# A change to a kernel

A Trainium2 kernel in raw Bass. Each change is traced through the code before it is run; then its result is given, and at the end why.

## The inputs

From the reference program:

~~~python
D_MODEL = 1024
BATCH = 1
SEQ = 512
DEPTH = 2
GRID_W = 64
CTX_LEN = 256
N_MIXERS = 2
N_GLA_LAYERS = (DEPTH + 1) // 2
N_MLA_LAYERS = DEPTH // 2
EPS = 1e-6
GLA_HEADS = 4
GLA_DK = D_MODEL // 2 // GLA_HEADS
GLA_DV = D_MODEL // GLA_HEADS
GLA_GATE_RANK = 16
GLA_GATE_NORMALIZER = 16.0
GLA_CHUNK = 64
GLA_IN = 2 * GLA_HEADS * GLA_DK + 2 * GLA_HEADS * GLA_DV
MLA_HEADS = 8
MLA_NOPE = 128
MLA_ROPE = 64
MLA_QK = MLA_NOPE + MLA_ROPE
MLA_V = 128
MLA_Q_RANK = 384
MLA_KV_RANK = 256
MLA_DOWN = MLA_Q_RANK + MLA_KV_RANK + MLA_ROPE
ROPE_THETA = 10000.0
ROPE_FREQS = MLA_ROPE // 4
Q_BLOCK = 128
D_FF = 2816
CONV_W = 3
HEAD_DIM = 64
SWA_Q_HEADS = 8
SWA_KV_HEADS = 2
WINDOW = 128
BLOCK = 128
DIFF_HEADS = 4
DIFF_QK_DIM = 64
DIFF_V_DIM = 2 * DIFF_QK_DIM
D_FF_2 = ((8 * D_MODEL // 3 + 127) // 128) * 128
CONV_WIDTH = 3
NEG = -1e30
SWA_Q = SWA_Q_HEADS * HEAD_DIM
SWA_KV = SWA_KV_HEADS * HEAD_DIM
DIFF_Q = DIFF_HEADS * 2 * DIFF_QK_DIM
DIFF_V = DIFF_HEADS * DIFF_V_DIM
def setup_inputs(seed=0):
    out = dict(first_inputs(seed))
    for name, value in second_inputs(seed + 1).items():
        if name != "x":
            out[name + "_2"] = value
    return out
def setup_inputs(seed=0):
    import zlib
    import numpy as np
    out = dict(_drawn_inputs(seed))
    spreads = {}
    factors = {'gla_gate_b': 4.126,
     'gla_out_norm': 4.358,
     'mla_q_lora_norm': 8.0,
     'mla_kv_lora_norm': 3.168,
     'mla_q_norm': 8.0,
     'mla_k_norm': 8.0,
     'ffn_conv_b': 3.029,
     'qn_a_2': 8.0,
     'kn_a_2': 8.0,
     'sink_2': 8.0,
     'qn_b_2': 5.516,
     'kn_b_2': 5.922,
     'lk2_2': 4.175,
     'subln_2': 3.916,
     'g_ffn_2': 3.25,
     'conv_b_2': 4.673}
    for name, (base, spread) in spreads.items():
        noise = np.random.default_rng([zlib.crc32(name.encode()), seed]).standard_normal(out[name].shape)
        drawn = base * np.exp(spread * noise) if base else spread * noise
        out[name] = __import__('jax').numpy.asarray(drawn.astype(out[name].dtype))
    for name, factor in factors.items():
        out[name] = (out[name] * factor).astype(out[name].dtype)
    return out
~~~

## The kernel

This version passes the check below. Parts that the changes do not touch are left out, as marked.

~~~python
from contextlib import ExitStack
import numpy as np
import concourse.bass as bass
from concourse import mybir
F32 = mybir.dt.float32
F32R = mybir.dt.float32r
I32 = mybir.dt.int32
ALU = mybir.AluOpType
ACT = mybir.ActivationFunctionType
AX = mybir.AxisListType
P = 128
D = 1024
DT = D // P
NX, NC_ = 512, 256
NT = NX + NC_
# ... lines 16 to 19 left out
FIRST_RAW = 3
# ... lines 21 to 41 left out
C_ID, C_ONE, C_BLK, C_LAM, C_SEL, C_FIX = 0, 128, 256, 384, 390, 392
# ... lines 43 to 84 left out
        self.sems, self.n, self.passed = sems, {k: 0 for k in sems}, []
    def at(self, name, lag=0, on=None):
        v = self.n[name] - lag
        return (self.sems[on or name], v) if v > 0 else None
    def next(self, name, by=1):
        self.n[name] += by
        return self.at(name)
    def out(self, name, by=1):
        self.n[name] += by
        self.passed = [*self.passed[-1:], self.at(name)]
        return self.sems[name], by
# ... lines 96 to 202 left out
def mla_specs(QN0, QR0, MK0, MV0):
    s = [dict(kind="norm", latent="q", k=3, dmas=2, segs=ONLY_X, half=True, dim=64, gain="qn_rope",
              dst=QR0 + j * NX, rope=QR0 + j * NX) for j in range(4)]
    s += [dict(kind="norm", latent="q", k=3, dmas=1, segs=ONLY_X, half=False, dim=P, gain="qn_nope",
               dst=QN0 + h * NX) for h in range(8)]
    s += [dict(kind="norm", latent="kv", k=2, dmas=1, segs=ALL, half=False, dim=P, gain="kn_nope",
               dst=MK0 + h * NT) for h in range(8)]
    return s
def second_specs(QA0, KA0, VA0, QB0, KB0, VB0):
    def normed(dst, gain, dmas=1):
        return dict(kind="norm", k=8, dmas=dmas, segs=ONLY_X, half=True, dim=64, gain=gain, dst=dst, rope=dst)
    def turned(dst, pitch):
        return dict(kind="turn", k=8, dmas=1, segs=ONLY_X, dst=dst, pitch=pitch)
    s = [normed(QA0 + j * NX, "qn_a", 2) for j in range(4)]
    s += [normed(KA0, "kn_a"), turned(VA0, P)]
    s += [normed(QB0 + m * NX, "qn_b") for m in range(4)]
    s += [normed(KB0 + m * NX, "kn_b") for m in range(4)]
    s += [turned(VB0 + m * P, NX) for m in range(4)]
    return s
def build(nc, A, out):
    ctx = ExitStack()
    with ctx:
        def sb(name, shape, dt=F32):
            return ctx.enter_context(nc.sbuf_tensor(name, shape, dt))
# ... lines 227 to 240 stand in the diff
        CS = sb("silu_c", [P, 2 * DT + 30])
        ADA_IN = sb("modulation_weights", [P, 1024])
        ST = sb("row_stats", [P, 64])
        DEC = sb("chunk_decay", [P, 2, 7 * NCH])
        LAM = sb("lambdas", [P, 8])
        G1S = sb("ones_gate", [P, DT])
        VT = sb("vectors", [P, N_VEC])
# ... lines 248 to 269 left out
        PS = ctx.enter_context(nc.psum_tensor("psum", [P, 8, 512], F32))
# ... lines 271 to 324 left out
        def in_two(at, pitch, first, then):
            return lambda j: at + j * pitch if j < first else then + (j - first) * pitch
# ... lines 327 to 360 left out
        def halves(ap):
            return ap.rearrange("p (a b) -> p a b", a=2)
        RS = X[:, 0:2, NX:NT]
        SCALED = [ADA_IN[:, 0:NX], ADA_IN[:, NX:2 * NX]]
        QA0, KA0, VA0, QB0, KB0, VB0, PT2, E2 = 8192, 10240, 10752, 11264, 13312, 15360, 17408, 19456
        names = """setup_dma x_in0 x_in1 x_in2 x_in3 x_in4 x_in5 x_in6 x_in7 pc_dma w_in0 w_in1 w_in2 w_in3 w_in4 w_in5 ada_in0 ada_in1 ada_in2 ada_in3 ada_in4 ada_in5 ada_in6 ada_in7 rows_in rows_silu block_in0 block_in1 block_in2 block_in3 late_in0 late_in1 out_dma w2_dma
            vt_in ready act_own dve_own w_hi w_lo lin_done free_a free_v
            tr_done cs_made ada_done ada_turned rows_made mod_made res_sq sq_added sum_done rs_made t_made h_hi h_done
# ... lines 369 to 375 stand in the diff
            if kind == 1:
                return v_("conv_w", l * 132 + tap * 44 + part * FT + half * FH + i)
            return v_("conv_w2", l * 66 + tap * FT + half * FH + i)
        def bias_col(kind, l, part, half, i):
# ... lines 380 to 413 left out
        def turned(h, v):
# ... lines 415 to 442 left out
        MLA_ROPES, ROPES, ROPE_LAG = 5, 13, 4
        MLA_TAILS = 20
        KPE_TURNED = f_(8448, NX)
        ROTATED = [ADA_IN[:, 0:NX], ADA_IN[:, NX:2 * NX]]
# ... lines 447 to 452 stand in the diff
        def one_over_sums(q):
            return f_(E2 + (1 + q // 2) * 1024 + 6 * P + q % 2 * P, P)
        def band_step(n):
            return 2 * (n - BAND) if BAND <= n < 18 else None
        def window(q):
            return max(0, q - 1), min(3, q + 1) - max(0, q - 1) + 1
        block = ctx.enter_context(nc.Block())
        const, weights = A["const"], A["weights"]
        NFIX = [C_FIX + i * PC for i in range(4)]
# ... lines 462 to 512 left out
        def _(pool):
            C = Counts(sems)
            pool.dma_start(CF[:, :], const[:, 0:C_FIX]).then_inc(*C.out("setup_dma", 16))
            def swap_rows(to, dst, landed):
                for row in range(2):
                    pool.dma_start(to[row:P:2, :], AF[1 - row:P:2, dst:dst + NX]).then_inc(*C.out(landed, 16))
            def swap(dst, made, turned):
                pool.wait_ge(sems["tail_made"], made)
# ... lines 521 to 526 stand in the diff
                    pool.wait_ge(sems["mod_made"], FIRST + b - 1)
                pool.dma_start(ada_block(b), A["ada"][b]).then_inc(*C.out(f"late_in{b % 2}", 16))
            pool.wait_ge(sems["kpe_made"], 1)
            swap_rows(KPE_TURNED, KPE0, "kpe_in")
            specs = mla_specs(QN0, QR0, MK0, MV0)
            for n in range(4):
                swap(specs[n]["rope"], n + 1, n)
            specs = second_specs(QA0, KA0, VA0, QB0, KB0, VB0)
# ... lines 535 to 547 stand in the diff
                for t in tiles:
                    if inside is None:
                        pe.wait_ge(sems["w_lo"], t + 1)
                    wait(pe, C.at(free, lag=slots - 1) if freed is None else freed or None)
                    C.n[free] += 1
                n_k = ROWS[tiles[0]]
                for k in range(n_k):
# ... lines 555 to 557 left out
                    for t in tiles:
                        if inside is not None and k == 0:
                            pe.wait_ge(sems["w_lo"], t + 1)
                        for a, (w, x) in enumerate(((w_hi(t), hi), (w_hi(t), lo), (w_lo(t), hi))):
                            for s, m in pieces(segs):
                                last = mm(lin_at(t, segs, slots, upper)[:, s:s + m], w[:, c], x(k, s, m),
# ... lines 564 to 574 left out
            def norm_sum(segs, at=None):
                dst = at if at is not None else ffn_sum(C.n["lin_done"]) if segs is ALL else PS[:, 4, :]
                pe.wait_ge(*C.next("sq_added", 6))
                for s, n in pieces(segs):
                    mm(dst[:, s:s + n], ones, SQSUM[:, s:s + n], start=True, stop=False)
                pe.wait_ge(*C.next("res_sq", 8))
                for s, n in pieces(segs):
                    last = mm(dst[:, s:s + n], ones, T[:, 5, s:s + n], start=False, stop=True)
# ... lines 583 to 585 left out
            def modulation(k):
# ... lines 587 to 589 left out
                for a in range(DT):
                    j = a % 4
                    last = mm(PS[32 * j:32 * j + 32, 6 + k % 2, 0:256], CS[:, 2 * a:2 * a + 32], ada_weights(k)[:, a * 256:(a + 1) * 256],
                              start=(a < 4), stop=(a >= 4))
                last.then_inc(*C.out("ada_done"))
            def turn_modulation(k):
                pe.wait_ge(sems["rows_made"], k + 1)
                for v in range(2):
                    last = mm(PS[:, 6 + k % 2, 256 + 2 * v:258 + 2 * v], mod_rows(k)[:, v * P:(v + 1) * P], CF[:, C_SEL:C_SEL + 2],
# ... lines 599 to 601 left out
            def first_sum():
                for k in (0, 1, 2, 3, 7):
# ... lines 604 to 607 left out
                    for s, n in pieces(ALL):
                        last = mm(pair(0)[:, s:s + n], ones, FIRST_SQ[k][:, s:s + n], start=(k == 0), stop=(k == 7))
# ... lines 610 to 620 left out
            linear(3, ALL, hi, lo, "free_a", 4, progress("h_done", 8), inside=ahead_of)
            def values_tile(u, c):
                t = C.n["lin_done"]
                pe.wait_ge(sems["w_lo"], t + 1)
                for r in range(NTT):
                    if c == 0:
                        if u == 0 and r == 4:
                            pe.wait_ge(*C.at("free_a", lag=1))
                        if u == 1 and r == 0:
                            pe.wait_ge(*C.at("free_a"))
# ... lines 631 to 633 left out
                    for k in range(2):
                        w = slice(k * NX, (k + 1) * NX)
                        h, l = hi(2 * c + k)[:, rows], lo(2 * c + k)[:, rows]
                        mm(gla_value_bank(u, r), h, w_hi(t)[:, w], start=(c == 0 and k == 0), stop=False)
                        mm(gla_value_bank(u, r), l, w_hi(t)[:, w], start=False, stop=False)
                        last = mm(gla_value_bank(u, r), h, w_lo(t)[:, w], start=False, stop=(c == 3 and k == 1))
# ... lines 640 to 667 left out
            pe.wait_ge(*C.at("free_a"))
# ... lines 669 to 688 left out
                def at(d, t):
                    return PS[:, d, t * P:(t + 1) * P] if t < 4 else PS[:, 2, d * 256 + (t - 4) * P:d * 256 + (t - 3) * P]
# ... lines 691 to 707 left out
            for h in range(GH):
                first = C.n["upd"]
# ... lines 710 to 715 left out
                def carried(j):
                    for d in range(2):
                        t = GLA_ORDER[d][j]
                        pe.wait_ge(sems["upd"], first + 2 * (j - 1) + d + 1)
# ... lines 720 to 781 left out
            class Tail:
                def __init__(self):
                    self.n = 0
                def stage2(self, spec, behind):
                    par = self.n % 2
                    self.n += 1
                    pe.wait_ge(*C.at("free_a", lag=behind))
# ... lines 789 to 830 left out
            specs = mla_specs(QN0, QR0, MK0, MV0)
# ... lines 832 to 845 left out
            def value_row(i):
# ... lines 847 to 849 left out
                if i < 4:
                    pe.wait_ge(*C.at("free_a", lag=int(i < 2)))
# ... lines 852 to 854 left out
                for k in range(2):
                    w = slice(k * NX, (k + 1) * NX)
                    rows_hi, rows_lo = r_(a + k * NT, P), r_(a + 1536 + k * NT, P)
                    mm(value_bank(i), rows_hi, w_hi(t)[:, w], start=(k == 0), stop=False)
                    mm(value_bank(i), rows_lo, w_hi(t)[:, w], start=False, stop=False)
                    last = mm(value_bank(i), rows_hi, w_lo(t)[:, w], start=False, stop=(k == 1))
# ... lines 861 to 864 left out
            pipeline(specs, lin, first_values)
            VM = AF[:, MV0:MV0 + 6 * D].rearrange("p (t v) -> p t v", v=D)
            first = C.n["nm_made"]
            def block_of(n):
                return 2 * (n // 8) + n % 2, n // 2 % 4
            def plain(n):
                h, q = block_of(n)
                if n >= 2:
                    pe.wait_ge(sems["e_made"], n - 1)
                for a, m in ((0, NX), (NX, NC_)):
                    mm(flat(2 + n % 2)[:, a:a + m], f_(QN0 + h * NX + q * P, P), f_(MK0 + h * NT + a, m), start=True, stop=False)
            def rotated(p):
                for a, m in ((0, NX), (NX, NC_)):
                    for n in (2 * p, 2 * p + 1):
                        h, q = block_of(n)
                        rows = slice(64 * (n % 2), 64 * (n % 2) + 64)
                        last = mm(flat(2 + n % 2)[:, a:a + m], AF[rows, QR0 + h // 2 * NX + q * P:QR0 + h // 2 * NX + (q + 1) * P],
                                  AF[rows, KPE0 + a:KPE0 + a + m], start=False, stop=True)
                last.then_inc(*C.out("sc_done"))
            def turn(n):
                pe.wait_ge(sems["p_made"], n + 1)
                if n:
                    pe.wait_ge(sems["pt_made"], n)
                for t in range(6):
                    last = pe.transpose(flat(0)[:, t * P:(t + 1) * P], E1[n % 4][:, t * P:(t + 1) * P], ident)
                last.then_inc(*C.out("tp_done"))
            def values(n):
                h, q = block_of(n)
                pe.wait_ge(sems["pt_made"], n + 1)
                if q == 0 and h >= 2:
                    pe.wait_ge(sems["y_done"], h - 1)
                for t in range(6):
                    last = mm(PS[:, 2 + h % 2, q * P:(q + 1) * P], VM[:, t, h * P:(h + 1) * P], PT1[n % 4][:, t * P:(t + 1) * P],
                              start=(t == 0), stop=(t == 5))
                if q == 3:
                    last.then_inc(*C.out("pv_done"))
# ... lines 901 to 922 left out
            for name in ("nm_made", "e_made", "p_made", "pt_made"):
                C.n[name] += 32
            residual(ONLY_X, hi_of(NX), lo_of(NX), progress("y_done", 8), 2, 4)
            ffn(ONLY_X)
            specs = second_specs(QA0, KA0, VA0, QB0, KB0, VB0)
# ... lines 928 to 930 left out
            for l in range(2):
                def sums():
                    norm_sum(ONLY_X)
                    pe.wait_ge(*C.next("lam_in"))
                    mm(PS[:, 5, 0:2], ones, ST[:, 32:34], start=True, stop=True).then_inc(*C.out("lam_sum"))
                first, t0 = C.n["free_a"], C.n["lin_done"]
                tails, turns, normed = C.n["tail_sum"], MLA_ROPES + ROPES * l, MLA_NORMS + 13 * l
                base, fed = C.n["nm_made"], C.n["y_done"]
                def taken_from(n):
                    if specs[n]["kind"] == "norm":
                        pe.wait_ge(sems["tail_rs"], normed + sum(s["kind"] == "norm" for s in specs[:n + 1]))
# ... lines 942 to 953 stand in the diff
                def scores(n):
                    if n >= 16:
                        return
                    j, q = n // 4, n % 4
# ... lines 958 to 961 left out
                    else:
                        pe.wait_ge(sems["nm_made"], base + n)
                    for hf in range(2):
                        last = mm(PS[:, 4 + hf, 0:n_k * P],
# ... lines 966 to 968 left out
                def turn(n):
# ... lines 970 to 973 left out
                    pe.wait_ge(sems["e_made" if n < SCALED_AFTER else "p_made"], base + n + 1)
                    if n:
                        pe.wait_ge(sems["pt_made"], base + n)
                    if 2 <= n <= SCALED_AFTER + 1:
                        pe.wait_ge(sems["factor_made"], SCALED_AFTER * l + n - 1)
                    for hf in range(2):
                        for t in range(n_k):
                            a = E2 + q * 1024 + hf * n_k * P + t * P
                            last = pe.transpose(PS[:, 6 + hf, t * P:(t + 1) * P], f_(a, P), ident)
                    if 1 <= n <= SCALED_AFTER:
                        pe.wait_ge(sems["p_made"], base + n)
                        last = pe.transpose(PS[:, 6, 3 * P:4 * P], one_over_sums((n - 1) % 4), ident)
                    last.then_inc(*C.out("tp_done"))
                def values(n):
# ... lines 988 to 991 left out
                    pe.wait_ge(sems["pt_made"], base + n + 1)
                    if q == 0 and j:
                        pe.wait_ge(sems["y_scaled"], 3 * l + j)
                    for t in range(n_k):
                        for hf in range(2):
                            a = PT2 + (q % 2) * 1024 + hf * n_k * P + t * P
                            last = mm(PS[64 * hf:64 * hf + 64, 2, q * P:(q + 1) * P],
                                      f_(VA0 + (lo_k + t) * P + 64 * hf, 64), f_(a, P), start=(t == 0), stop=(t == n_k - 1))
                    last.then_inc(*C.out("pv_done"))
                wide = base + 16
                def wide_scores(n):
# ... lines 1003 to 1005 left out
                    if n == 0:
                        pe.wait_ge(sems["nm_made"], wide)
                    elif n == 1:
                        pe.wait_ge(sems["pt_made"], wide)
                    else:
                        pe.wait_ge(sems["e_made"], wide + n - 1)
                    for c in range(2):
                        last = mm(PS[:, 4 + 2 * (n % 2) + c, :],
# ... lines 1014 to 1016 left out
                def between(n):
                    p = band_step(n)
                    def at(k):
                        if n == 0 and k == 3:
                            sums()
                        if p is not None:
                            if k == 0:
                                scores(p)
                            if k == 2:
                                turn(p - 1)
                            if k == 4:
                                values(p - 2)
# ... lines 1029 to 1035 stand in the diff
                        if p is not None:
                            if k == 6:
                                turn(p)
                            if k == 7:
                                values(p - 1)
                    return at
                ready = progress("raw_done", 8)
                for n in range(18):
                    linear(1, ONLY_X, raw_hi, raw_lo, "free_a", 2, ready if n == 0 else None, between(n), t0)
                for name in ("nm_made", "e_made", "p_made", "pt_made"):
                    C.n[name] += 16
                base = C.n["nm_made"]
                def turn(n):
                    pe.wait_ge(sems["p_made"], base + n + 1)
                    if n:
                        pe.wait_ge(sems["pt_made"], base + n)
                    else:
                        taken_from(17)
                    for t in range(4):
                        last = pe.transpose(PS[:, 0, t * P:(t + 1) * P], f_(E2 + n % 4 * 1024 + t * P, P), ident)
                    last.then_inc(*C.out("tp_done"))
                def values(n):
                    j, q = n // 4, n % 4
                    pe.wait_ge(sems["pt_made"], base + n + 1)
                    if j and (j < 3 or q == 0):
                        pe.wait_ge(*C.at("sub_rs"))
                    elif j == 0:
                        pe.wait_ge(sems["y_done"], fed + 4)
                    rows = slice(q * P, (q + 1) * P) if j == 3 else slice(0, NX)
                    for t in range(4):
                        last = mm(PS[:, 2, rows], VB[:, t, j * P:(j + 1) * P], PTB[:, t, rows], start=(t == 0), stop=(t == 3))
                    if q == 3:
                        last.then_inc(*C.out("pv_done"))
                def square_sum(j):
                    pe.wait_ge(*C.next("od_made"))
                    C.n["sub_rs"] += 1
                    mm(PS[:, 0 if j == 3 else 2, :], ones, T[:, 1, 0:NX], start=True, stop=True).then_inc(*C.out("sum_done"))
# ... lines 1073 to 1088 left out
                ready = progress("y_done", 4)
# ... lines 1090 to 1092 left out
                after = C.n["lin_done"]
                def last_block(k, t):
                    if k == 0 and t == after:
                        values(15)
                    if k == 0 and t == after + 2:
                        square_sum(3)
                for name in ("nm_made", "e_made", "p_made", "pt_made"):
                    C.n[name] += 16
                residual(ONLY_X, lambda k, a, n: hi2(k + 4, a, n), lambda k, a, n: lo2(k + 4, a, n), progress("y_done", 4), 3, 4, inside=last_block)
                ffn(ONLY_X, True)
        @block.scalar
        def _(act):
            C = Counts(sems)
            eps = CF[:, C_LAM + 5:C_LAM + 6]
            def step(out_, in_, func, signal, after=None, **kw):
                wait(act, after or C.before_last())
                act.activation(out_, in_, func, **kw).then_inc(*C.out(signal))
            def load_set(which):
                act.add_instruction(mybir.InstLoadActFuncSet(name=nc.get_next_instruction_name(), act_func_set_id=which))
            def inverse_root(dst, src, dim, signal):
                step(dst, src, ACT.Ln, "act_own", scale=1.0 / dim, bias=eps)
                step(dst, dst, ACT.Exp, signal, after=C.at("act_own"), scale=-0.5)
            def split_to(last):
                while C.n["w_hi"] <= min(last, N_TILES - 1):
                    t = C.n["w_hi"]
                    act.wait_ge(sems[f"w_in{t % N_IN}"], 16 * (t // N_IN + 1))
                    step(w_hi(t), raw(t), ACT.Copy, "w_hi")
            def ahead():
                t = C.n["lin_done"]
                C.n["lin_done"] += 1
                split_to(t + 2)
                if C.n["w_hi"] == t + 3 and t + 3 < N_TILES and FREED[t + 3] < t:
                    split_to(t + 3)
                return t
            def norm(segs, shift, dim=D, splits=((2, 2),)):
# ... lines 1128 to 1142 left out
            def up_norm(segs, shift):
# ... lines 1144 to 1148 left out
                for k in range(DT):
                    act.wait_ge(*C.next("t_made"))
                    for s in segs:
                        to = wide_of(0)(k, s[0], seg_n(s)) if segs is ALL else hi_of(NX)(k, s[0], seg_n(s))
                        step(to, T[:, (0, 1, 3)[k % 3], s[0]:s[1]], ACT.Identity,
                             "h_hi" if s is segs[-1] else "act_own", bias=shift(k, s))
                    if k in (2, 5, 7):
                        split_to(t + {2: 3, 5: 4, 7: 5}[k])
            def factor():
                load_set(LN_EXP_SET)
                act.wait_ge(*C.next("sum_done"))
                inverse_root(RS, halves(PS[:, 4, :]), D, "rs_made")
            def raw_high(m, segs, rows):
                for s in segs:
                    step(rows["part"](m, 0, s), X[:, m, s[0]:s[1]], ACT.Identity,
                         "act_own" if rows["shift"] or s is not segs[-1] else "raw_hi", scale=rows["gain"](m, s), bias=v_("zero"))
                if rows["shift"]:
                    step(rows["shift"](m, 0), rows["mod"](m), ACT.Copy, "raw_hi")
            def residual(segs, squares, rows=None):
                nt, added = width(segs), C.n["sq_added"]
                for m in range(8):
# ... lines 1170 to 1172 left out
                    else:
                        ahead()
# ... lines 1175 to 1191 left out
            def ffn_up(kind, l, half, segs):
                nt = width(segs)
                for i in range(FH):
                    raw = kind == 2
                    for part in range(2):
                        t = ahead()
# ... lines 1198 to 1201 left out
                        if kind == 1 or part == 0:
# ... lines 1203 to 1205 left out
                            elif half == 0 and 2 * i + part < FIRST_RAW:
# ... lines 1207 to 1210 left out
                                for s in segs:
                                    of = raw_shift(2 * i + part)
                                    step(src[:, s[0]:s[1]], src[:, s[0]:s[1]], ACT.Identity, "act_own",
# ... lines 1214 to 1216 left out
                            step(T[:, part, 0:nt], src, ACT.Identity, "u_made",
                                 after=C.at("act_own") if half == 0 and 2 * i + part < FIRST_RAW and kind == 1 else None,
# ... lines 1219 to 1225 left out
                    step(r_(act_row(i, nt), nt), T[:, 3, 0:nt], ACT.Copy, "act_hi")
# ... lines 1227 to 1244 left out
            def mod_shift(l, kind):
                base = l * 96 + (0 if kind == 0 else 24) * 2
                return lambda k, s: MOD[:, base + 2 * k + (0 if s is SEG_X else 1):base + 2 * k + (0 if s is SEG_X else 1) + 1]
            split_to(0)
            act.wait_ge(*C.next("setup_dma", 16))
            norm(ALL, mod_shift(0, 0), splits=((-1, 1), (0, 2), (5, 3)))
            load_set(SILU_SET)
            def softplus(h):
                act.wait_ge(*C.next("z_done", 2))
                to = [log_gate(h, d) for d in range(2)]
                for d in range(2):
                    step(to[d], work(d), ACT.Abs, "act_own")
                for d in range(2):
                    step(to[d], to[d], ACT.Exp, "act_own", scale=-1.0)
# ... lines 1259 to 1275 left out
            for m in range(25):
                t = ahead()
                if 9 <= m <= 16:
                    for r in range(NTT if m in (12, 16) else 0):
                        act.wait_ge(*(C.next("tr_done") if r < NTT - 1 else C.at("lin_done")))
                        step(f_(V0 + r * D + (m - 9) // 4 * NX, NX), gla_value_bank((m - 9) // 4, r), ACT.Copy, "vt_done")
# ... lines 1282 to 1286 left out
                if m == 0:
                    step(f_(Z1_0, NT), src, ACT.Identity, "free_a", bias=v_("gate_one"))
                elif m <= 8:
                    step(f_(QK0 + (m - 1) * NT, NT), src, ACT.Copy, "free_a")
                else:
                    step(f_(R0 + (m - 17) * NT, NT), src, ACT.Silu, "free_a")
# ... lines 1293 to 1309 left out
            def keys_turned(h):
                act.wait_ge(*C.next("kt_done"))
                for d in range(2):
                    step(gla_tile(h, 4 + d), work(d), ACT.Copy, "kt_made")
            def high(h):
                for v in range(2):
                    act.wait_ge(*C.next("gated"))
                    step(r_(y_tile(h, v), NT), GATED[v], ACT.Copy, "h_hi")
            def taken(h):
                act.wait_ge(*C.next("o_done"))
                for n in range(2):
                    step(T[:, 4 + n, :], PSF[:, n * NT:(n + 1) * NT], ACT.Copy, "o_taken")
            def squared_out():
                for t in range(NTT):
                    scrap = (SQSUM, T[:, 3])[t % 2][:, 512:768]
                    step(scrap, normed_piece(t), ACT.Square, "sq_made", after=C.at("o_taken") if t == 0 else None,
                         accum_out=ST[:, t:t + 1])
            def normed():
                step(ST[:, 8:8 + NTT], ST[:, 0:NTT], ACT.Ln, "act_own", after=C.at("sq_made"), scale=1.0 / 256, bias=eps)
                step(ST[:, 8:8 + NTT], ST[:, 8:8 + NTT], ACT.Exp, "act_own", after=C.at("act_own"), scale=-0.5)
                for t in range(NTT):
                    step(normed_piece(t), normed_piece(t), ACT.Identity, "on_made", after=C.at("act_own") if t == 0 else None,
# ... lines 1332 to 1370 left out
            def pipeline(specs, slots, latents):
                for n in range(len(specs) + 1):
# ... lines 1373 to 1385 left out
                    if n >= 1:
                        par, sp_ = (n - 1) % 2, specs[n - 1]
                        C.n["tail_sum"] += 1
                        if sp_["kind"] == "norm":
# ... lines 1390 to 1396 left out
            def squares(m):
                n_t, nt, base, _, _ = LATENTS[m]
                wait(act, C.at("free_a"))
# ... lines 1400 to 1404 left out
            def latent_high(m):
                n_t, nt, _, _, dst = LATENTS[m]
                for t in range(n_t):
                    act.wait_ge(*C.next("t_made"))
                    if m:
                        step(thirds(r_(dst + t * nt, nt)), KV_BUFS[t], ACT.Copy, "h_hi")
                    else:
                        step(r_(dst + t * nt, nt), T[:, 3 if t % 2 == 0 else 5, 0:nt], ACT.Copy, "h_hi")
            def latents(n):
# ... lines 1414 to 1419 left out
                if n == 20:
                    ahead()
                    value_row(0)
            def value_row(i):
                act.wait_ge(*value_ready(i))
                step(value_rows(i), value_bank(i), ACT.Copy, "v_even")
            for m in range(6):
                ahead()
                act.wait_ge(*C.next("down_taken"))
                segs = ONLY_X if m < 3 else ALL
                for s in segs:
                    part = down_latent(m)[:, s[0]:s[1]]
                    step(part, part, ACT.Identity, "free_a" if s is segs[-1] else "act_own",
# ... lines 1433 to 1443 left out
            def exps(n):
                b = n % 2
                act.wait_ge(*C.next("nm_made"))
                step(E1[n % 4], flat(2 + b), ACT.Exp, "e_made", scale=SC,
                     bias=ST[:, 16 * b + 1:16 * b + 2], accum_out=ST[:, 16 * b + 2:16 * b + 3])
            def turned(n):
                act.wait_ge(*C.next("tp_done"))
                step(PT1[n % 4], flat(0), ACT.Copy, "pt_made")
            def outputs(h):
                act.wait_ge(*C.next("pv_done"))
                step(r_(h * NX, NX), PS[:, 2 + h % 2, :], ACT.Copy, "y_hi")
            value_row(2)
            value_row(4)
            ahead()
# ... lines 1458 to 1462 left out
            for p in range(18):
                for s in (2 * p, 2 * p + 1):
                    if 2 <= s < 32:
                        exps(s)
                    if 2 <= s < 34:
                        turned(s - 2)
# ... lines 1469 to 1472 left out
            specs = second_specs(QA0, KA0, VA0, QB0, KB0, VB0)
            SC = 0.125
            for l in range(2):
# ... lines 1476 to 1478 left out
                ahead()
                tails, summed = C.n["tail_made"], C.n["tail_sum"]
                def squared(n):
                    act.wait_ge(*C.next("raw_scaled"))
# ... lines 1483 to 1488 stand in the diff
                    act.wait_ge(sems["tail_sum"], summed + n + 1)
                    if n >= 2:
                        act.wait_ge(sems["tail_made"], tails + n - 1)
                    inverse_root(T[:, 4 + n % 2, 0:NX], PS[:, 0, :], 64, "tail_rs")
                def exps(n):
# ... lines 1494 to 1496 left out
                    act.wait_ge(*C.next("nm_made"))
                    for hf in range(2):
                        e = f_(E2 + q * 1024 + hf * w, w)
                        step(e, e, ACT.Exp, "act_own", scale=-1.0, bias=ST[:, 16 * q + 4 + hf:16 * q + 5 + hf],
                             accum_out=ST[:, 16 * q + 8 + hf:16 * q + 9 + hf])
                    step(ST[:, 16 * q + 10:16 * q + 12], ST[:, 16 * q + 6:16 * q + 8], ACT.Exp, "e_made")
                def turned(n):
# ... lines 1504 to 1506 left out
                    act.wait_ge(*C.next("tp_done"))
                    step(f_(PT2 + n % 2 * 1024, 2 * w).rearrange("p (h k) -> p h k", h=2), PS[:, 6:8, 0:w], ACT.Copy, "pt_made")
                C.n["pv_done"] += SCALED_AFTER
                def factor_copied(n):
# ... lines 1511 to 1513 left out
                    if q == 0 and j >= 2:
                        act.wait_ge(sems["y_scaled"], 3 * l + j - 1)
                    step(FACTOR[j % 2][:, q * P:(q + 1) * P], PS[:, 6, 3 * P:4 * P], ACT.Copy, "factor_made")
                def outputs(j):
                    if j < 3:
                        act.wait_ge(*C.next("y_scaled"))
                        step(halves(r_(j * NX, NX)), NORMED, ACT.Copy, "y_hi")
                    else:
                        act.wait_ge(*C.next("pv_done", 4))
                        step(r_(j * NX, NX), PS[:, 2, :], ACT.Copy, "y_hi")
                def wide_exps(n):
                    q = n % 4
                    act.wait_ge(*C.next("nm_made"))
                    for c in range(2):
                        step(f_(E2 + q * 1024 + c * NX, NX), PS[:, 4 + 2 * (n % 2) + c, :], ACT.Exp,
                             "e_made" if c else "act_own", scale=SC, bias=ST[:, 16 * q + 4 + c:16 * q + 5 + c],
                             accum_out=ST[:, 16 * q + 8 + c:16 * q + 9 + c])
# ... lines 1531 to 1539 stand in the diff
                        factor_copied(p - 2)
                        tail_root(n - 1)
                    if p is not None:
                        turned(p)
                        exps(p + 1)
# ... lines 1545 to 1553 left out
                def turned(n):
                    act.wait_ge(*C.next("tp_done"))
                    step(PTB[:, :, n % 4 * P:(n % 4 + 1) * P], PS[:, 0, :].rearrange("p (t q) -> p t q", q=P),
                         ACT.Copy, "pt_made")
                def taken(j):
                    act.wait_ge(*C.next("pv_done"))
                    if j == 3:
                        step(T[:, 1, 0:NX], PS[:, 2, :], ACT.Square, "od_made")
                    step(T[:, 0, 0:NX], PS[:, 2, :], ACT.Copy, "act_own")
                    if j < 3:
                        step(T[:, 1, 0:NX], PS[:, 2, :], ACT.Square, "od_made")
# ... lines 1565 to 1567 left out
                def outputs(j):
                    act.wait_ge(*C.next("t_made"))
                    step(r_(j * NX + 4 * NX, NX), T[:, 3, 0:NX], ACT.Copy, "y_hi")
                for n in range(16):
                    if n % 2 == 0:
                        ahead()
                        C.n["free_v"] += 1
                    turned(n)
# ... lines 1576 to 1589 left out
        def _(dve):
            C = Counts(sems)
            def step(op, signal, *args, after=None, **kw):
                wait(dve, after or C.before_last())
                op(*args, **kw).then_inc(*C.out(signal))
            tt, stt, ts, cp = dve.tensor_tensor, dve.scalar_tensor_tensor, dve.tensor_scalar, dve.tensor_copy
            def split_to(last):
                while C.n["w_lo"] <= min(last, N_TILES - 1):
                    t = C.n["w_lo"]
                    dve.wait_ge(sems["w_hi"], t + 1)
                    step(tt, "w_lo", w_lo(t), raw(t), w_hi(t).bitcast(F32), ALU.subtract)
            def ahead():
                t = C.n["lin_done"]
                C.n["lin_done"] += 1
                split_to(t + 2)
                return t
            def up_norm(segs, gain, shift):
# ... lines 1607 to 1614 left out
                def taken(j):
# ... lines 1616 to 1618 left out
                    step(tt, "up_taken", halves(raw_taken_to(segs, j)), halves(src[:, 0:nt]), halves(T[:, 2, 0:nt]), ALU.mult)
                scaled(0)
                for k in range(DT):
# ... lines 1622 to 1624 left out
                    for s in segs:
                        hi, lo = [wide_of(n)(k, s[0], seg_n(s)) if segs is ALL else (hi_of, lo_of)[n](NX)(k, s[0], seg_n(s)) for n in range(2)]
                        step(stt, "h_done" if s is segs[-1] else "dve_own", lo,
                             T[:, (0, 1, 3)[k % 3], s[0]:s[1]], shift(k, s), hi.bitcast(F32), ALU.add, ALU.subtract)
# ... lines 1629 to 1855 left out
            def masked(h, fill):
# ... lines 1857 to 1873 left out
                halves = [T[:, d, :].rearrange("p (a n) -> p a n", a=2) for d in range(2)]
# ... lines 1875 to 2046 left out
            def probs(n):
                b = n % 2
                dve.wait_ge(*C.next("e_made"))
                step(dve.reciprocal, "dve_own", ST[:, 16 * b + 3:16 * b + 4], ST[:, 16 * b + 2:16 * b + 3])
                step(ts, "p_made", E1[n % 4], E1[n % 4], ST[:, 16 * b + 3:16 * b + 4], None, ALU.mult, after=C.at("dve_own"))
            def low(h):
                dve.wait_ge(*C.next("y_hi"))
# ... lines 2054 to 2079 left out
            specs = second_specs(QA0, KA0, VA0, QB0, KB0, VB0)
# ... lines 2081 to 2084 left out
            for l in range(2):
# ... lines 2086 to 2107 left out
                def probs(n):
                    e, s, w, _ = stats(n)
                    dve.wait_ge(*C.next("e_made"))
# ... lines 2111 to 2116 left out
                    step(tt, "p_made", e, e, ST[:, s + 12:s + 14].rearrange("p (h o) -> p h o", o=1).broadcast_to([P, 2, w]), ALU.mult,
                         after=C.at("dve_own"))
                def values_scaled(j):
                    dve.wait_ge(*C.next("factor_made", 4))
                    dve.wait_ge(*C.next("pv_done", 4))
                    step(tt, "y_scaled", NORMED, halves(PS[:, 2, :]), halves(FACTOR[j % 2]), ALU.mult)
                def low(j):
                    dve.wait_ge(*C.next("y_hi"))
# ... lines 2125 to 2127 left out
                def scaled(n):
                    dve.wait_ge(sems["lin_done"], t0 + n + 1)
                    step(tt, "raw_scaled", halves(T[:, 2 + n % 2, 0:NX]), halves(lin_at(t0 + n, ONLY_X, 2, t0)), RS, ALU.mult,
                         after=C.at("tail_made") if n >= 2 else None)
# ... lines 2132 to 2146 left out
                def wide_probs(n):
                    s = 16 * (n % 4)
                    e = [f_(E2 + n % 4 * 1024 + c * NX, NX) for c in range(2)]
                    dve.wait_ge(*C.next("e_made"))
# ... lines 2151 to 2192 left out
                def low(j):
                    dve.wait_ge(*C.next("y_hi"))
# ... lines 2195 to 2233 left out
~~~

## The check

Each version is built for the chip and then run in the instruction-level simulator with its race detector on. The run must end, and the outputs must be finite and agree with the reference within bounds. A version can fail by a data race, a semaphore race, a deadlock, NaN or inf, wrong values, a read of memory that it has not written, or a refusal by the build. The simulator fills memory that was never written with NaN and refuses most reads of bytes that still belong to an earlier tile.

## Change 1, to the kernel above

~~~diff
--- before.py
+++ after.py
@@ -227,14 +227,16 @@
         as_loaded = ExitStack()
         AF = as_loaded.enter_context(nc.sbuf_tensor("arena", [P, ARENA], F32))
         RAW = as_loaded.enter_context(nc.sbuf_tensor("w_raw", [P, RING], F32))
+        T = as_loaded.enter_context(nc.sbuf_tensor("temps", [P, 6, NT], F32))
+        CF = as_loaded.enter_context(nc.sbuf_tensor("fixed_constants", [P, C_FIX], F32))
         as_loaded.close()
         AR = sb("arena_r", [P, ARENA], F32R)
         WL = sb("w_lo", [P, RING], F32R)
+        TR = sb("temps_r", [P, 6, NT], F32R)
+        CR = sb("fixed_r", [P, C_FIX], F32R)
         WH = sb("w_hi", [P, RING], F32R)
         X = sb("X", [P, DT, NT])
-        T = sb("temps", [P, 6, NT])
         SQSUM = sb("square_sum", [P, NT])
-        CF = sb("fixed_constants", [P, C_FIX])
         CP = sb("phase_constants", [P, PC])
         MOD = sb("modulation", [P, 2 * 48 * 2])
         GAIN = sb("norm_gains", [P, 64])
@@ -369,7 +371,7 @@
             vt_done z_shared z_done z_taken l_made b_made exps_made ends_made ks_made lk_made qk_made q2_made kt_done kt_made sc_done mt_made
             state_done upd o_done o_taken sq_made on_made ot_done ot_taken gated u_made silu_made prod_made act_hi act_ready
             tail_sum tail_rs tail_made rot_in0 rot_in1 kpe_in rope_made down_taken key_taken v_done v_even v_odd up_taken lat_sq lat_sum kpe_squared cn_done kpe_made
-            nm_made e_made p_made tp_done pt_made pv_done factor_made y_scaled y_hi y_done od_made
+            tail_hi tail_lo nm_made e_made p_made tp_done pt_made pv_done factor_made y_scaled y_hi y_done od_made
             lam_in lam_sum lam_exp sub_rs zero_made raw_hi raw_done raw_scaled dve_gate""".split()
         sems = {n: ctx.enter_context(nc.semaphore(n)) for n in names}
         def conv_col(kind, l, tap, part, half, i):
@@ -447,6 +449,10 @@
         PT1 = [AF[:, PT0 + i * NT:PT0 + (i + 1) * NT] for i in range(4)]
         PTB = AF[:, PT2:PT2 + 2048].rearrange("p (t q) -> p t q", q=NX)
         BAND = 9
+        def square_high(n):
+            return TR[:, 2 * (n % 2):2 * (n % 2) + 2, NX:NT]
+        def square_low(n):
+            return TR[:, n % 2, 0:NX]
         SCALED_AFTER = 12
         NORMED = X[:, 2:4, NX:NT]
         FACTOR = [f_(E2 + q * 1024 + NX, NX) for q in (0, 3)]
@@ -521,6 +527,10 @@
                 if turned >= 2:
                     pool.wait_ge(sems["rope_made"], turned)
                 swap_rows(ROTATED[turned % 2], dst, f"rot_in{turned % 2}")
+            def low_square(n):
+                pool.wait_ge(*C.next("tail_hi"))
+                pool.tensor_tensor(halves(square_low(n)), halves(T[:, n % 2, 0:NX]), square_high(n).bitcast(F32),
+                                   ALU.subtract).then_inc(*C.out("tail_lo"))
             pool.wait_ge(sems["lin_done"], FFN_T[0] + 2)
             for b in range(MIX_BLOCKS, MIX_BLOCKS + FFN_BLOCKS):
                 if b >= MIX_BLOCKS + 2:
@@ -535,13 +545,16 @@
             for l in range(2):
                 turned = 4 + ROPES * l
                 for n in range(18):
-                    if specs[n].get("rope") is not None:
-                        swap(specs[n]["rope"], MLA_TAILS + 18 * l + n + 1, turned)
+                    if specs[n]["kind"] == "norm":
+                        low_square(n)
+                    if n and specs[n - 1].get("rope") is not None:
+                        swap(specs[n - 1]["rope"], MLA_TAILS + 18 * l + n, turned)
                         turned += 1
         @block.tensor
         def _(pe):
             C = Counts(sems)
             ident, ones, blk = CF[:, C_ID:C_ID + P], CF[:, C_ONE:C_ONE + P], CF[:, C_BLK:C_BLK + P]
+            blk_r = CR[:, C_BLK:C_BLK + P]
             mm = pe.matmul
             def linear(n, segs, hi, lo, free, slots, ready=None, between=None, upper=0, inside=None, freed=None):
                 tiles = range(C.n["lin_done"], C.n["lin_done"] + n)
@@ -942,12 +955,14 @@
                     else:
                         pe.wait_ge(sems["tail_made"], tails + n + 1)
                 def tail(n):
-                    pe.wait_ge(sems["free_a"], first + n + 1)
                     if n:
                         taken_from(n - 1)
                     if specs[n]["kind"] == "norm":
-                        last = mm(PS[:, 0, :], blk, T[:, n % 2, 0:NX], start=True, stop=True)
+                        pe.wait_ge(*C.next("tail_lo"))
+                        mm(halves(PS[:, 0, :]), blk_r, square_high(n), start=True, stop=False)
+                        last = mm(PS[:, 0, :], blk_r, square_low(n), start=False, stop=True)
                     else:
+                        pe.wait_ge(sems["free_a"], first + n + 1)
                         for t in range(4):
                             last = pe.transpose(PS[:, 0, t * P:(t + 1) * P], T[:, n % 2, t * P:(t + 1) * P], ident)
                     last.then_inc(*C.out("tail_sum"))
@@ -1029,7 +1044,7 @@
                                 scores(p + 1)
                         if n == 17 and k == 3:
                             wide_scores(0)
-                        if n and k == (3 if p is None else 5):
+                        if n and k == (6 if p is None else 5):
                             tail(n - 1)
                         if n == 17 and k == 6:
                             wide_scores(1)
@@ -1483,6 +1498,8 @@
                     if n >= 2:
                         act.wait_ge(sems["tail_sum"], summed + n - 1)
                     step(T[:, n % 2, 0:NX], T[:, 2 + n % 2, 0:NX], ACT.Square if specs[n]["kind"] == "norm" else ACT.Copy, "free_a")
+                    if specs[n]["kind"] == "norm":
+                        step(square_high(n), halves(T[:, n % 2, 0:NX]), ACT.Copy, "tail_hi", after=C.at("free_a"))
                 def tail_root(n):
                     if specs[n]["kind"] != "norm":
                         return
@@ -1531,9 +1548,9 @@
                 for n in range(1, 18):
                     squared(n - 1)
                     p = band_step(n)
+                    ahead()
                     if p is None:
                         tail_root(n - 1)
-                    ahead()
                     if p is not None:
                         turned(p - 1)
                         exps(p)
~~~

### Trace

1. Hunks in order.
 - Allocation: T and CF move into `as_loaded`; TR and CR (F32R) are allocated after AR and WL.
 - Names: semaphores `tail_hi` and `tail_lo`.
 - `square_high(n)` is TR rows 2(n%2) and 2(n%2)+1, columns 512:768. `square_low(n)` is TR row n%2, columns 0:512.
 - Pool: `low_square(n)` is added, and the swap loop now handles spec n-1.
 - PE: `blk_r`. A norm tail becomes two F32R matmuls into bank 0 and waits on `tail_lo`; `free_a` is kept only for turn tails.
 - PE: the tail moves from k=3 to k=6 where no band step exists.
 - ACT: a second Copy in `squared`. `ahead()` goes before `tail_root`.

2. Do the aliases coincide? The first stack opens AF, RAW, T, CF and closes. Then AR, WL, TR, CR open with shapes [P,ARENA], [P,RING], [P,6,NT], [P,C_FIX], all 4-byte, the same sizes in the same order. TR therefore lies on T and CR on CF. T and CF lose their old places, so the total does not grow. Using T after its stack closes follows the form of AF and RAW.

3. Who writes the bytes under the new names?
 - TR is written by ACT (`square_high`) and Pool (`square_low`) before PE reads it.
 - CR is written by no instruction under that name. Its bytes come from `pool.dma_start(CF[:, :], const[:, 0:C_FIX])`, long before the second blocks, so the memory is not unwritten.
 - The contents of blk are not printed. With `inverse_root(..., 64, ...)` dividing by 64, the block must be ones, which lose nothing in a rounded format.
 - Whether the builder objects to an F32R operand whose bytes arrived through an F32 name is not shown; the Trainium skill does not say. It stays a risk.

4. Operand legality.
 - Pool: `pool.tensor_tensor(halves(square_low(n)), halves(T[:, n % 2, 0:NX]), square_high(n).bitcast(F32), ALU.subtract)`. All three are [P,2,256] and in SBUF. The Trainium skill's GPSIMD reference forbids only PSUM here. The output covers exactly the bytes of in0, element on element, and each core stays on its own 16 partitions, so the in-place form is sound.
 - PE: both operands are F32R. The first moving operand is [P,2,256] into `halves(PS[:, 0, :])`, the second [P,512]. Each output is 512 fp32, one bank. `start=True` comes first, then `start=False, stop=True` over the same columns, so the second adds to the first. The sum is blk·hi + blk·lo, which is the square to about twice the rounded precision. Values hold.

5. Order within one norm tail, n=0.
 - ACT writes the square into T[:,0,0:512] and increments `free_a`. The Copy to `square_high(0)` has `after=C.at("free_a")`, so it waits for the completed square, then increments `tail_hi`.
 - Pool waits `C.next("tail_hi")`=1, overwrites T row 0 and increments `tail_lo`. ACT's read of row 0 has completed by then.
 - PE waits `C.next("tail_lo")`=1 and reads both parts. `tail_lo` implies `tail_hi`, which implies `free_a`, so dropping the direct wait loses nothing.
 - Bank 0: for n ≥ 1, `taken_from(n - 1)` still waits for ACT or DVE to have read it.

6. Reuse, n=2 (middle), and the counts.
 - Before rewriting T row 0, ACT waits `tail_sum >= summed + 1`, which is tail(0) complete on PE. The same wait covers `square_high(2)`, rows 0:2 columns 512:768, and Pool's accesses through `tail_lo`.
 - Odd n uses high rows 2:4, columns 512:768. `scaled` writes T[:,2+n%2,0:NX] and `tail_root` T[:,4+n%2,0:NX], both columns below 512. No overlap.
 - The norms per l are n=0..4 and 6..13, which is 13. `tail_hi` and `tail_lo` rise by 13 per l, and each consumer's `next` runs under the same `kind == "norm"` test. n=5 and 14..17 skip on all three engines.
 - For l=1, n=0, the last old reader of these high rows is tail 12 of l=0. ACT has since waited on `tail_sum` for later tails, so this closes. The earlier full-width users of T, in the first layers, lie behind many cross-engine waits, though their lines are partly left out.

7. Pool's swap order. Iteration n issues low(n), then swap(n-1) waiting on `MLA_TAILS + 18 * l + n`. The old value for spec m was m+1, and with m=n-1 this is the same. The last rope is spec 13, taken at n=14, so none is lost. `turned` still rises once per rope.

8. Could Pool's in-order queue close a cycle? swap(n-1) waits on `rope_made` for two ropes back, rope(n-3), and low(n+1) stands behind it.
 - The cycle exists only if DVE needs tail(n+1) before rope(n-3). The DVE lines that place the ropes are left out.
 - `ROPE_LAG` is 4, and the last rope spec 13 plus 4 is 17. Placed so, rope(n-3) falls in iteration n+1, which needs at most tail(n), fed by low(n), ahead of swap(n-1). No cycle.
 - Trip n=3: low(3), then swap(2) waits for rope(0), at DVE iteration 4, which needs at most tail(3). That is met.
 - Trip n=14: no low; swap(13) waits for rope(11), at iteration 15; no low follows in this l.
 - The skipped n=5 only loosens the distances.
 - The reverse cycle, DVE needing swap(n-1) before scaled(n), would need a lag of one or less.

9. The moved PE tail and ACT `ahead()`.
 - For n<9, ACT does `squared(n - 1)`, then `ahead()`, then `tail_root(n - 1)`. PE in linear n at k=6 waits `tail_lo` for n-1, whose source `squared(n - 1)` precedes `ahead()`. `taken_from(n - 2)` needs `tail_root(n - 2)` from the previous iteration, or DVE's taking of a turn.
 - So PE finishes linear n without ACT leaving `ahead()`, and a weight slot freed by tile t can still arrive. `split_to(t + 3)` requires `FREED[t + 3] < t`, whose tile is done.
 - At n≥9 the tail stays at k=5 and `ahead()` already stood before `turned`.
 - k=6 does not collide with `wide_scores(1)`, which is at n=17, where p=16.

10. Neighbours and names. The added ACT Copy sits between a square and the next step, which waits through `before_last`. `halves` is defined in `build` and visible to Pool and PE; the printed DVE list named `halves` is local to one helper. The two extra semaphores leave the list below the 256 on the core, of which some are reserved.

11. Weighing. No printed line gives an unordered access, an unmatched count or a wrong sum. The riskiest access is Pool's in-place overwrite of T row n%2, closed by `pool.wait_ge(*C.next("tail_hi"))` before it and `pe.wait_ge(*C.next("tail_lo"))` after it. Remaining doubts are the unseen rope placement on DVE (a hang) and the builder's view of CR (a refusal). The forecast is that this version should pass.

Verdict before the run: it passes the check (chance of passing: 77 in 100).

### Result

The version read memory that it had not written, or went out of bounds.

~~~text
RuntimeError: Attempt to read data for sbuf tensor fixed_r (id: 13) accessed memory that's potentially conflicting with
  - fixed_constants (line 231, 
~~~

## Trying a fix

The message refuses a read of `fixed_r` (id 13), because its bytes conflict with `fixed_constants`; line 231 is that tensor's allocation, and the text is cut there. The change lays `CR` on `CF`, but only `pool.dma_start(CF[:, :], ...)` fills the bytes. A norm `tail` then reads `blk_r` from `CR`, a name nothing has written. Step 3 noted this, but took the DMA under `CF` as enough and feared only the builder. `TR` differs: `square_high` and `square_low` are both written under it before PE reads. The repair needs a write of the block under `CR`, after the last reads of `blk` and before the first norm tail of the second mixer. An ACT copy in place before the layer loop supplies it without space, and a new semaphore orders PE behind it.

~~~diff
--- before.py
+++ after.py
@@ -372,5 +372,5 @@
             state_done upd o_done o_taken sq_made on_made ot_done ot_taken gated u_made silu_made prod_made act_hi act_ready
             tail_sum tail_rs tail_made rot_in0 rot_in1 kpe_in rope_made down_taken key_taken v_done v_even v_odd up_taken lat_sq lat_sum kpe_squared cn_done kpe_made
-            tail_hi tail_lo nm_made e_made p_made tp_done pt_made pv_done factor_made y_scaled y_hi y_done od_made
+            blk_made tail_hi tail_lo nm_made e_made p_made tp_done pt_made pv_done factor_made y_scaled y_hi y_done od_made
             lam_in lam_sum lam_exp sub_rs zero_made raw_hi raw_done raw_scaled dve_gate""".split()
         sems = {n: ctx.enter_context(nc.semaphore(n)) for n in names}
@@ -960,4 +960,5 @@
                     if specs[n]["kind"] == "norm":
                         pe.wait_ge(*C.next("tail_lo"))
+                        pe.wait_ge(sems["blk_made"], 1)
                         mm(halves(PS[:, 0, :]), blk_r, square_high(n), start=True, stop=False)
                         last = mm(PS[:, 0, :], blk_r, square_low(n), start=False, stop=True)
@@ -1488,4 +1489,5 @@
             specs = second_specs(QA0, KA0, VA0, QB0, KB0, VB0)
             SC = 0.125
+            step(CR[:, C_BLK:C_BLK + P], CF[:, C_BLK:C_BLK + P], ACT.Copy, "blk_made")
             for l in range(2):
                 factor()
~~~

Columns 256 to 384 are now written under `CR`, and PE waits for that write, so the refused read should be covered. The count is 1 once, never reset, so both layers pass it; no space is added. Identity and ones keep their `CF` bytes. The main risk is a left-out read of `blk` through `CF` after the copy; printed later code likely has none. The earlier readers lie behind the feed-forward waits. A hidden hang in the rope order also remains possible. Chance of passing: 80 in 100.

The patched version passed the check.

The run confirms that a write of the block through `CR`, which PE waits for, ends the refusal; the patched version was not run on a chip. The in-place copy stores the same bytes if the block holds only ones and zeros, so PE then reads the values that the DMA left there and the patch only quiets the check. It gives up no part of the change. That no later `CF` read of `blk` follows, and that the earlier ones are ordered before the copy, rested on left-out lines. The repeated `blk_made` wait could stand once before PE's layer loop; whether it is needed was not tested alone.

## Why change 1 failed

The rule is the stated check's: it "refuses most reads of bytes that still belong to an earlier tile". A load through the old name does not pass ownership to the new one. Before the change, the tail's matmul took `blk` through `CF`, the name under which the DMA had filled it.

On a chip the bytes would be the DMA's constants at the same address, so this refusal is the checker's only. Not run.

The trace in hindsight. Step 3 went wrong. It found the missing write under the new name, then closed it with "so the memory is not unwritten". That tests only one half of the stated check; the other half, bytes that still belong to an earlier tile, was not applied. The doubt was sent instead to the builder's view of F32R, and step 11 kept it as a possible refusal by the build.

The printed code offered a further contrast: the `split_to` helpers write `w_hi(t)` and `w_lo(t)`, by their names parts of WH and WL. Of the two tensors that the change adds, CR alone had a reader and no writer.

Step 2 is incomplete: it checks that sizes and order coincide, not which name owns the bytes. Step 8's rope placement rests partly on a guess from `ROPE_LAG`; the patched version, which leaves those lines alone, ended its run. Step 11 also misplaced the risk: it called Pool's overwrite of T row n%2 the riskiest access, which the patched version leaves as it was, while the read of `blk_r` was not weighed as an access at all.

To carry over. When a change lays a second tensor over a closed one's bytes, list for each column range read through the new name a write through that name, with no write through the old name between it and the read; for most reads a load made through the old name does not count in this check.
